# A change to a kernel

A Trainium2 kernel in raw Bass. Each change is traced through the code before it is run; then its result is given, and at the end why.

## The inputs

From the reference program:

~~~python
D_MODEL = 1024
BATCH = 1
SEQ = 512
DEPTH = 2
GRID_W = 64
CTX_LEN = 256
N_MIXERS = 2
BLK = 128
WINDOW = 128
ROPE_BASE = 10000.0
EPS = 1e-6
NEG_INF = -1e30
A_HEADS = 16
A_KV_HEADS = 4
A_GROUP = A_HEADS // A_KV_HEADS
A_HEAD_DIM = 64
A_WIDTH = A_HEADS * A_HEAD_DIM
A_KV_WIDTH = A_KV_HEADS * A_HEAD_DIM
A_IN = A_WIDTH + 2 * A_KV_WIDTH + A_WIDTH
B_HEADS = 16
B_NOPE = 64
B_ROPE = 32
B_V = 64
B_Q_RANK = 256
B_KV_RANK = 128
B_WIDTH = B_HEADS * B_V
B_IN = B_Q_RANK + B_KV_RANK + B_ROPE + B_WIDTH
CHUNK = 64
HEAD_DIM = 64
ROPE_THETA = 10000.0
A_Q_HEADS = (D_MODEL // 2) // HEAD_DIM
A_KV_HEADS_2 = A_Q_HEADS // 4
A_WINDOW = 128
A_PREV_CHUNKS = A_WINDOW // CHUNK
B_KEY_DIM = 128
B_VAL_DIM = 128
B_HEADS_2 = (D_MODEL // 2) // B_VAL_DIM
B_BLOCK = 32
C_HEADS = D_MODEL // HEAD_DIM
C_PREV_CHUNKS = 8
REL_CLIP = 128
D_FF = 2816
CONV_WIDTH = 3
A_Q_DIM = A_Q_HEADS * HEAD_DIM
A_KV_DIM = A_KV_HEADS_2 * HEAD_DIM
B_QK_DIM = B_HEADS_2 * B_KEY_DIM
ODD_IN = 3 * C_DIM
def setup_inputs(seed=0):
    out = dict(first_inputs(seed))
    for name, value in second_inputs(seed + 1).items():
        if name != "x":
            out[name + "_2"] = value
    return out
def setup_inputs(seed=0):
    import zlib
    import numpy as np
    out = dict(_drawn_inputs(seed))
    spreads = {}
    factors = {'norm_g_0': 4.621,
     'a_sinks_0': 8.0,
     'norm_g_1': 7.003,
     'b_q_norm_1': 8.0,
     'b_kv_norm_1': 4.59,
     'even_sinks_2': 8.0,
     'hgrn_norm_w_2': 3.477,
     'ffn_conv_b_2': 3.54}
    for name, (base, spread) in spreads.items():
        noise = np.random.default_rng([zlib.crc32(name.encode()), seed]).standard_normal(out[name].shape)
        drawn = base * np.exp(spread * noise) if base else spread * noise
        out[name] = __import__('jax').numpy.asarray(drawn.astype(out[name].dtype))
    for name, factor in factors.items():
        out[name] = (out[name] * factor).astype(out[name].dtype)
    return out
~~~

## The kernel

This version passes the check below. Parts that the changes do not touch are left out, as marked.

~~~python
from contextlib import ExitStack
import numpy as np
import concourse.bass as bass
from concourse import mybir
F32 = mybir.dt.float32
BF16 = mybir.dt.bfloat16
F32R = mybir.dt.float32r
U8 = mybir.dt.uint8
U32 = mybir.dt.uint32
ALU = mybir.AluOpType
ACT = mybir.ActivationFunctionType
AX_X = mybir.AxisListType.X
P = 128
D = 1024
KC = D // P
S = 512
C = 256
R = S + C
NT = S // P
# ... lines 20 to 41 left out
class Signal:
    def __init__(self, sem, name, values, final):
        self.sem, self.name, self.values, self.final, self.n = sem, name, values, final, 0
    def mark(self, *key):
        self.n += 1
        self.values[(self.name, key)] = self.n
        return self.sem, 1
    def __getitem__(self, key):
        key = key if isinstance(key, tuple) else (key,)
        if self.final:
            return self.sem, self.values[(self.name, key)]
        return self.sem, self.values.get((self.name, key), 1)
def build(nc, d, out, band_dram, values, final):
    ctx = ExitStack()
    with ctx:
        def sb(name, shape, dt=F32):
            return ctx.enter_context(nc.sbuf_tensor(name, shape, dt))
        def signal(name):
            return Signal(ctx.enter_context(nc.semaphore(name)), name, values, final)
        ps = ctx.enter_context(nc.psum_tensor("ps", [P, 8, 512], F32))
# ... lines 62 to 75 left out
        GB = over("GB", 0, 5120)
# ... lines 77 to 107 left out
        ctx.enter_context(nc.sbuf_tensor("regions", [P, max(overlays)], F32))
# ... lines 109 to 117 left out
        rotm = sb("rotm", [P, 2, P])
# ... lines 119 to 171 left out
        def rows(name, w, c0, n):
# ... lines 173 to 240 left out
        def ahead(act, key, more):
            upto = min(split_at[key] + more, len(split_keys) - 1)
            while split_done[0] <= upto:
                k = split_keys[split_done[0]]
                if split_done[0] >= SPLIT:
                    act.wait_ge(*grouped[values.get(("last use", split_keys[split_done[0] - SPLIT]), ())])
# ... lines 247 to 253 left out
        def claim(pe, b, *next_readers):
            for sgn, key in readers[b]:
                pe.wait_ge(*sgn[key])
            readers[b] = list(next_readers)
            return ps[:, b, :]
        def lin_bank(key):
            b = LIN[turn["lin"] % len(LIN)]
            turn["lin"] += 1
            values[("bank", key)] = b
            return b
# ... lines 264 to 268 left out
        def bank(key):
            return ps[:, values.get(("bank", key), 0), :]
# ... lines 271 to 281 left out
        def norm_square(act, st, k, src, rows):
            if k >= 2:
                act.wait_ge(*statted[st, k - 2])
            nc.scalar.activation(SQ[:, k % 2, 0:rows], src, ACT.Square).then_inc(*squared.mark(st, k))
# ... lines 286 to 303 left out
                nc.tensor.matmul(ps[:, values[("bank", "warm")], :], identb[:, :], maskb[:, :], start=True, stop=True)
# ... lines 305 to 314 left out
        def norm_spread(pe, st, nt, *next_readers):
            pe.wait_ge(*diag_made[st])
            for a, n in [(0, min(nt, 4))] + ([(4, nt - 4)] if nt > 4 else []):
                b = lin_bank(("rinv", st, a))
                claim(pe, b, *next_readers)
                for i in range(n):
                    ins = nc.tensor.matmul(ps[:, b, i * P:(i + 1) * P], STAT[:, 1, a + i:a + i + 1].to_broadcast([P, P]),
# ... lines 322 to 325 left out
        def score_span(A, r, i):
            tl = A["jobs"][r]["tiles"][i]
            n = 2 * (A["at"](r, i) % 2)
            return ps[:, n:n + 2, :].rearrange("p a b -> p (a b)")[:, tl["off"]:tl["off"] + tl["n"] * P]
        def att_scores(pe, A, r, i):
# ... lines 331 to 333 left out
            for b in (n, n + 1):
                claim(pe, b, (exp_made, (A["name"], r, i)))
# ... lines 336 to 338 left out
            for c0, w, lhs, rhs in job["tiles"][i]["parts"]:
                c0 += job["tiles"][i]["off"]
                banks.setdefault(n + c0 // 512, []).append((c0, w, lhs, rhs))
            for bk, ms in banks.items():
                for q, (c0, w, lhs, rhs) in enumerate(ms):
                    ins = nc.tensor.matmul(ps[:, bk, c0 % 512:c0 % 512 + w], lhs, rhs,
                                           start=(q == 0), stop=(q == len(ms) - 1), skip_group_check=True)
            ins.then_inc(*scores_made.mark(A["name"], r, i))
        def att_max(dve, A, r, i):
# ... lines 348 to 356 left out
            nc.vector.tensor_scalar(nb, MX[:, t % 4:t % 4 + 1], -A["scale"],
                                    NSINK[:, job["sink"]:job["sink"] + 1], ALU.mult, ALU.min)\
# ... lines 359 to 366 left out
            nc.scalar.activation(PB[:, t % 4, 0:job["tiles"][i]["n"] * P], score_span(A, r, i), ACT.Exp,
                                 bias=NB[:, r % 4, i:i + 1], scale=A["scale"], accum_out=SUM[:, r % 4, i:i + 1])\
# ... lines 369 to 373 left out
        def att_rcp(dve, A, r):
# ... lines 375 to 377 left out
            if A["jobs"][r]["sink"] is not None:
                dve.wait_ge(*sink_made[A["name"], r])
                chain(dve, dve_step, nc.vector.tensor_tensor(SUM[:, a:a + 2, 0:nq], SUM[:, a:a + 2, 0:nq],
                                                             ESK[:, a:a + 2, 0:nq], ALU.add))
            nc.vector.reciprocal(RCP[:, a:a + 2, 0:nq], SUM[:, a:a + 2, 0:nq]).then_inc(*rcp_made.mark(A["name"], r))
        def att_spread(pe, A, r):
            key = ("bc", A["name"], r)
            b = t_bank(key)
            claim(pe, b, (bc_made, (A["name"], r)))
            pe.wait_ge(*rcp_made[A["name"], r])
            for i in range(A["jobs"][r]["nq"]):
                for h in (r - 1, r):
                    p0 = HD * (h % 2)
                    ins = nc.tensor.matmul(ps[p0:p0 + HD, b, i * P:(i + 1) * P],
# ... lines 392 to 394 left out
        def att_spread_keep(act, A, r):
# ... lines 396 to 399 left out
            nc.scalar.activation(A["bc"][:, 0:w], bank(("bc", A["name"], r))[:, 0:w], ACT.Copy)\
                .then_inc(*bc_made.mark(A["name"], r))
        def att_turn(pe, A, r, i):
            t = A["at"](r, i)
            pe.wait_ge(*exp_made[A["name"], r, i])
            for g, (first, blks, eng) in enumerate(A["jobs"][r]["tiles"][i]["lots"]):
                key = (A["name"], r, i, g)
                b = t_bank(("t",) + key)
                claim(pe, b, (pt_dve if eng == "dve" else pt_act, key))
                for q in range(len(blks)):
                    ins = nc.tensor.transpose(ps[:, b, q * P:(q + 1) * P],
                                              PB[:, t % 4, (first + q) * P:(first + q + 1) * P], ident[:, :])
                ins.then_inc(*turned.mark(*key))
        def att_keep(eng_name, A, r, i):
            for g, (first, blks, eng) in enumerate(A["jobs"][r]["tiles"][i]["lots"]):
# ... lines 415 to 423 left out
                src = bank(("t",) + key)[:, 0:len(blks) * P].rearrange("p (b q) -> p b q", q=P)
# ... lines 425 to 428 left out
        def att_pv(pe, A, r, q0, q1):
            n = len(A["jobs"][r]["pv"])
            if q0 == 0:
                claim(pe, 7, (o_made, (A["name"], A["jobs"][r]["pair"])))
# ... lines 433 to 436 left out
            for q in range(q0, q1):
                for h in (r - 1, r):
# ... lines 439 to 441 left out
                    ins = nc.tensor.matmul(ps[p0:p0 + HD, 7, a:z], v, PT[at][:, blk, q0_ + a:q0_ + z], start=(q == 0),
# ... lines 443 to 491 left out
        def att_pool(pool, A):
            for t in range(A["steps"]):
                if t in A["spread_at"]:
# ... lines 495 to 497 left out
                    nc.gpsimd.tensor_tensor(g, g, A["bc"][:, 0:g.shape[-1]], ALU.mult)\
# ... lines 499 to 570 left out
        def rope_products(dve, key, src, cos, sin, n, swap):
# ... lines 572 to 574 left out
            nc.vector.tensor_tensor(TMP[0:kp, 3, 0:n], src, cos, ALU.mult).then_inc(*dve_out.mark("cosed", *key))
            dve.wait_ge(*dve_out[("swapped",) + key])
            nc.vector.tensor_tensor(TMP[0:kp, 2, 0:n], TMP[0:kp, 2, 0:n], sin, ALU.mult)\
                .then_inc(*dve_out.mark("sinned", *key))
        def rope_sum(dve, key, dsts, n):
            dve.wait_ge(*dve_out[("sinned",) + key])
            for dst, p0, p1 in dsts:
                ins = nc.vector.tensor_tensor(dst, TMP[p0:p1, 2, 0:n], TMP[p0:p1, 3, 0:n], ALU.add)
# ... lines 583 to 607 left out
        e_i = part(15872, 2048).rearrange("p (t n) -> p t n", n=S)
# ... lines 609 to 623 left out
        def a_jobs():
            jobs = []
            for m in range(8):
                for seg in ("lat", "ctx"):
                    for hh in range(2):
# ... lines 629 to 632 left out
                        if seg == "lat":
                            for i in range(NT):
                                q = a_q2[m % 2][:, hh, i * P:(i + 1) * P]
                                lo, hi = max(i - 1, 0), min(i + 2, NT)
# ... lines 637 to 646 left out
                            pv += [(b, max(b - 1, 0) * P, min(b + 2, NT) * P, v(b)) for b in range(NT)]
# ... lines 648 to 661 left out
        def a_keep(dve, job, r):
# ... lines 663 to 666 left out
            chain(dve, dve_step, nc.vector.tensor_tensor(g, ps[:, 7, 0:nr], g, ALU.mult))
            two_parts(dve, a_oh[:, m, r0:r0 + nr], a_ol[:, m, r0:r0 + nr], g, ("A", (m, seg)))
        fill_at = {int(2.6 * f): f for f in range(len(fillers) + 1)}
        def a_fill_pe(pe, t):
# ... lines 671 to 673 left out
            if r and r % KC == 0:
                l, g, _ = fillers[r - KC]
                b = t_bank(("mods", l, g))
                claim(pe, b, (dve_out, ("mod", l, g)))
                pe.wait_ge(*dve_out["mrow", r - 1])
                for h in range(2):
                    ins = nc.tensor.matmul(ps[:, b, 8 * h:8 * h + 8], MROW[:, h * P:(h + 1) * P], sel8[:, :],
                                           start=True, stop=True)
                ins.then_inc(*grouped.mark("mods", l, g))
            if r < len(fillers):
                key = ("ada",) + fillers[r]
                b = t_bank(key)
                claim(pe, b, (dve_out, ("mrow", r)))
                landed_wait(pe, key)
                w, k = raw_slot(key), fillers[r][2]
                for j in range(4):
                    ins = nc.tensor.matmul(ps[32 * j:32 * j + 32, b, 0:256], SIL[:, k, :],
# ... lines 691 to 693 left out
        def a_fill_dve(dve, t):
# ... lines 695 to 697 left out
            if r and r % KC == 0:
                l, g, _ = fillers[r - KC]
                dve.wait_ge(*grouped["mods", l, g])
                src = bank(("mods", l, g))[:, 0:16].rearrange("p (h j s) -> p j h s", h=2, s=2)
                at = VCOL[f"ada_b_{l}"] + 8 * g
                for j in range(2):
                    ins = nc.vector.tensor_tensor(
                        MODS[:, l, 8 * g:8 * g + 8, j].rearrange("p (j h) -> p j h", h=2), src[:, :, :, j],
                        COL[:, at:at + 8].rearrange("p (j h) -> p j h", h=2), ALU.add)
                ins.then_inc(*dve_out.mark("mod", l, g))
            if r < len(fillers):
                key = ("ada",) + fillers[r]
                dve.wait_ge(*grouped[key])
                if fillers[r][2] == 0:
                    if r:
                        dve.wait_ge(*grouped["mods", *fillers[r - KC][:2]])
                    ins = nc.vector.tensor_copy(MROW[:, :], bank(key)[:, 0:256])
                else:
                    dve.wait_ge(*dve_out["mrow", r - 1])
                    ins = nc.vector.tensor_tensor(MROW[:, :], MROW[:, :], bank(key)[:, 0:256], ALU.add)
# ... lines 718 to 725 left out
        def b_jobs():
            jobs = []
            for m in range(16):
                p0 = HD * (m % 2)
                tiles = []
                for i in range(NT):
# ... lines 732 to 736 left out
                jobs.append({"nq": NT, "tiles": tiles, "pv": pv, "sink": None, "p0": p0, "pair": (m // 2, "lat")})
# ... lines 738 to 740 left out
        def b_keep(dve, job, r):
            g = b_gate(job)
            dve.wait_ge(*gated["B", r])
            nc.vector.tensor_tensor(g, ps[:, 7, :], g, ALU.mult).then_inc(*o_made.mark("B", job["pair"]))
        def b_prep_pe(pe, m, i):
            if i == 0:
                b = t_bank(("bq", m))
                claim(pe, b, (act_out, ("raw", "bq", m)))
                for k in range(2):
                    ins = nc.tensor.matmul(ps[0:96, b, :], b_uq[:, k, m * 96:(m + 1) * 96], b_cq[:, k, :],
                                           start=(k == 0), stop=(k == 1))
                ins.then_inc(*grouped.mark("bq", m))
            elif i < 3:
                a, n = ((0, S), (S, C))[i - 1]
                b = t_bank(("bk", m, a))
                claim(pe, b, (act_out, ("bk", m, a)))
                nc.tensor.matmul(ps[0:HD, b, 0:n], b_ukv[:, m * P:m * P + HD], b_ckv[:, a:a + n],
                                 start=True, stop=True).then_inc(*grouped.mark("bk", m, a))
        def b_prep_act(act, m, i):
            if i == 0:
# ... lines 761 to 763 left out
                nc.scalar.activation(b_raw[0:96, m % 2, :], bank(("bq", m))[0:96, :], ACT.Copy, scale=96 ** -0.5)\
                    .then_inc(*act_out.mark("raw", "bq", m))
            elif i < 3:
# ... lines 767 to 770 left out
                nc.scalar.activation(b_k[0:HD, m % 2, a:a + n], bank(("bk", m, a))[0:HD, 0:n], ACT.Copy)\
# ... lines 772 to 787 left out
        def e_jobs():
            jobs = []
            for m in range(4):
                for hh in range(2):
# ... lines 792 to 794 left out
                    for i in range(NT):
# ... lines 796 to 802 left out
                    for b in range(NT):
                        pv += [(b, b * P, (b + 1) * P, v(b))]
                        if b + 1 < NT:
                            pv += [(b, (b + 1) * P, (b + 2) * P, v(b))]
                    jobs.append({"nq": NT, "tiles": tiles, "pv": pv, "sink": 16 + 2 * m + hh, "p0": p0,
                                 "pair": (m, "lat")})
            return jobs
        def scaled_parts(dve, name, job, r, hi, lo):
            dve.wait_ge(*bc_made[name, r])
            chain(dve, dve_step, nc.vector.tensor_tensor(OT, ps[:, 7, :], BC, ALU.mult))
# ... lines 813 to 818 left out
        def o_jobs():
            jobs = []
            for m in range(16):
                p0 = HD * (m % 2)
                tiles = []
                for i in range(NT):
# ... lines 825 to 828 left out
                pv = [(b, b * P, S, o_v[:, b, m * HD:(m + 1) * HD]) for b in range(NT)]
                jobs.append({"nq": NT, "tiles": tiles, "pv": pv, "sink": None, "p0": p0, "pair": (m // 2, "lat")})
# ... lines 831 to 859 left out
        def o_wait(pe, r, i):
            if i == 0:
                pe.wait_ge(*pool_out["band low", r])
# ... lines 863 to 870 left out
        def sync_program(sp):
# ... lines 872 to 874 left out
            sp.wait_ge(consts_in, 16 * values.get("nconst", 1))
            for k in range(8):
                sp.dma_start(ada0(k), d["ada_w_0"][k * P:(k + 1) * P, 0:2 * D]).then_inc(ada_in[k // 2], 16)
            for n, (key, src, kc, w, _) in enumerate(panels):
                if n >= RAW:
# ... lines 880 to 882 left out
                    else:
                        sp.wait_ge(*grouped[values.get(("last use", last[0]), ())])
# ... lines 885 to 887 left out
            for t in range(NT):
                sp.dma_start(out[0, t * P:(t + 1) * P, :], OUTB[:, t * D:(t + 1) * D]).then_inc(stored, 16)
            sp.wait_ge(stored, 16 * NT)
        def gpsimd_program(pool):
# ... lines 892 to 901 left out
            nc.gpsimd.tensor_copy(ext[:, 0:384], ext[:, 384:385].to_broadcast([16, 384]))\
                .then_inc(*pool_out.mark("ext"))
            pool.wait_ge(*pool_out["ext"])
# ... lines 905 to 908 left out
            pool.wait_ge(*dve_out["roped", "aq", 7])
            pool.dma_start(ROPE[:, :, :], d["k_rope_b"]).then_inc(rope_in[1], 16)
            split_low(pool, ("a_o", 7))
            pool.wait_ge(*x_made["ao", 7, "ctx"])
            pool.dma_start(b_ukv, d["b_w_ukv_1"]).then_inc(heads_in, 16)
            pool.dma_start(b_uq, d["b_w_uq_1"].rearrange("(k p) n -> p k n", p=P)).then_inc(heads_in, 16)
            split_low(pool, ("b_g", 7))
            att_pool(pool, ATT_B)
            pool.wait_ge(*dve_out["roped", "bq", 15])
# ... lines 918 to 924 stand in the diff
            pool.wait_ge(*split_lo[("o_q", 7),])
            for m in range(16):
                if m >= 2:
                    pool.wait_ge(*scores_made["O", m - 2, 3])
                pool.dma_start(o_band[:, m % 2, :], band_row(m)).then_inc(band_in[m % 2], 16)
                pool.wait_ge(band_in[m % 2], 16 * (m // 2 + 1))
                nc.gpsimd.memset(o_band[64:P, m % 2, 448:512], NEG).then_inc(*pool_out.mark("band", m))
                pool.wait_ge(*pool_out["band", m])
                nc.gpsimd.tensor_copy(o_bh[:, m % 2, :], o_band[:, m % 2, :]).then_inc(*pool_out.mark("band high", m))
                pool.wait_ge(*pool_out["band high", m])
                nc.gpsimd.tensor_tensor(o_bl[:, m % 2, :], o_band[:, m % 2, :], o_bh[:, m % 2, :].bitcast(F32),
                                        ALU.subtract).then_inc(*pool_out.mark("band low", m))
                pool.wait_ge(*pool_out["band low", m])
# ... lines 938 to 949 left out
        def tensor_program(pe):
            pe.wait_ge(consts_in, 16 * values.get("nconst", 1))
            pe.wait_ge(*const_made["o3"])
            pe.wait_ge(*dve_out["vr_zero"])
            claim(pe, 7, (dve_out, ("cols",)))
            for t, vs in enumerate(VEC_TILES):
                k = sum(n for _, n in vs)
                ins = nc.tensor.transpose(ps[:, 7, t * P:t * P + k], VR[0:k, t, :], ident[0:k, 0:k])
            ins.then_inc(*vec_turned.mark(0))
            pe.wait_ge(rows_in, 16 * 6)
            for t in range(6):
                for hf in range(2):
                    b = lin_bank(("xt", t, hf))
                    claim(pe, b, (act_out if hf else dve_out, ("xt", t, hf)))
                    for c in range(4):
                        ins = nc.tensor.transpose(ps[:, b, c * P:(c + 1) * P],
# ... lines 966 to 969 left out
            claim(pe, lin_bank("ada0"), (act_out, ("mrow0",)))
            for k in range(8):
                if k % 2 == 0:
                    pe.wait_ge(ada_in[k // 2], 32)
                for g in range(4):
                    ins = nc.tensor.matmul(ps[32 * g:32 * g + 32, values[("bank", "ada0")], :], SIL[:, k, :],
# ... lines 976 to 981 left out
            claim(pe, 7, (dve_out, ("modcols",)))
            pe.wait_ge(*act_out["mrow0"])
            for c in range(4):
                ins = nc.tensor.matmul(ps[:, 7, 8 * c:8 * c + 8], mrow0[:, c * P:(c + 1) * P], sel8[:, :],
# ... lines 986 to 1003 left out
            for t in range(NT):
                for hf in range(2):
                    b = lin_bank(("out", t, hf))
                    claim(pe, b, (act_out if hf else dve_out, ("out", t)))
                    for c in range(4):
                        ins = nc.tensor.transpose(ps[:, b, c * P:(c + 1) * P],
# ... lines 1010 to 1018 left out
        def lin(pe, stage, key, m, h_, segs, *reader_of, ready=None, split=True):
# ... lines 1020 to 1025 left out
            for name, r0, nr in segs:
                gk = (stage, m, name)
                b = lin_bank(gk)
                claim(pe, b, *[f(m, name) for f in reader_of])
                if ready:
                    for k in range(8):
                        pe.wait_ge(*ready(k))
                        if split:
                            ins = split_product(ps[:, b, 0:nr], lambda k: (wh[:, k, :], wl[:, k, :]), h_(r0, nr), [k],
                                                k == 0, k == 7)
                        else:
                            ins = nc.tensor.matmul(ps[:, b, 0:nr], w[:, k, :], h_(r0, nr)(k), start=(k == 0), stop=(k == 7))
                elif split:
                    ins = split_product(ps[:, b, 0:nr], lambda k: (wh[:, k, :], wl[:, k, :]), h_(r0, nr), range(8))
                else:
                    for k in range(8):
                        ins = nc.tensor.matmul(ps[:, b, 0:nr], w[:, k, :], h_(r0, nr)(k), start=(k == 0), stop=(k == 7))
# ... lines 1043 to 1045 left out
        def lin_pair(pe, two, h_, segs, ready):
            outs = []
            for stage, key, m, reader_of in two:
                pe.wait_ge(*split_lo[key,])
                for name, r0, nr in segs:
                    b = lin_bank((stage, m, name))
                    claim(pe, b, reader_of(m, name))
                    outs.append((stage, key, m, name, r0, nr, b))
            for k in range(8):
                pe.wait_ge(*ready(k))
                for stage, key, m, name, r0, nr, b in outs:
                    wh, wl = parts_of(key)
                    ins = split_product(ps[:, b, 0:nr], lambda k: (wh[:, k, :], wl[:, k, :]), h_(r0, nr), [k],
# ... lines 1059 to 1063 left out
        def lin_rows(pe, stage, name, c, nn, tiles, reader):
            for t in tiles:
                claim(pe, lin_bank((stage, t)), reader(t))
            for hf in range(2):
# ... lines 1068 to 1070 left out
                for t in tiles:
                    b = values[("bank", (stage, t))]
                    hs = h_at(t * P, P)
                    ins = split_product(ps[:, b, 0:nn], lambda k: hs(4 * hf + k), lambda k: (wh[:, k, :], wl[:, k, :]),
# ... lines 1075 to 1100 left out
        def mixer_b_pe(pe):
# ... lines 1102 to 1118 left out
            for t in range(6):
                for hf in range(2):
                    b = lin_bank(("bv", t, hf))
                    claim(pe, b, (act_out if hf else dve_out, ("bv", t, hf)))
                    nc.tensor.matmul(ps[:, b, :], b_ckv[:, t * P:(t + 1) * P], wkv[:, hf * 8:hf * 8 + 8, HD:P],
# ... lines 1124 to 1138 left out
        def even_pe(pe):
# ... lines 1140 to 1149 left out
            for i in range(2):
                lin_rows(pe, f"ei{i}", "e_i", i, 256, range(4), lambda t: (act_out, (f"ei{i}", t)))
# ... lines 1152 to 1167 left out
        g_vb = GB[:, 0:1024].rearrange("p (b n) -> p b n", n=512)
        g_ke = GB[:, 1024:1536].rearrange("p (t n) -> p t n", n=P)
# ... lines 1170 to 1173 left out
        def hgrn_pe(pe):
            for n in range(4):
                b = lin_bank(("ket", n))
                claim(pe, b, (act_out, ("ket", n)))
                pe.wait_ge(*dve_out["ke", n])
                for t in range(NT):
                    ins = nc.tensor.transpose(ps[:, b, t * P:(t + 1) * P], e_f[:, n, t * P:(t + 1) * P], ident[:, :])
                ins.then_inc(*grouped.mark("ket", n))
                b = lin_bank(("gs", n))
                claim(pe, b, (dve_out, ("gs", n)))
                pe.wait_ge(*dve_out["kd", n])
                pe.wait_ge(*dve_out["qd", n])
                for t in range(NT):
                    ins = nc.tensor.matmul(ps[:, b, t * P:(t + 1) * P], e_kd[:, n, t * P:(t + 1) * P],
# ... lines 1188 to 1199 stand in the diff
                        norm_spread(pe, f"g{n - 1}", 4, (dve_out, ("hg_n", n - 1)))
                claim(pe, 7, (dve_out, ("go", n)))
                pe.wait_ge(*dve_out["gs", n])
                for t in range(NT):
                    nc.tensor.matmul(ps[:, 7, t * P:(t + 1) * P], e_i[:, t, n * P:(n + 1) * P], g_s[:, t, :],
                                     start=(t == 0), stop=False, skip_group_check=True)
                for t in range(NT):
                    pe.wait_ge(*dve_out["st", n, t])
                    for b4 in range(4):
                        b = 4 * t + b4
                        ins = nc.tensor.matmul(ps[:, 7, b * 32:(b + 1) * 32], g_st[:, b, :],
# ... lines 1211 to 1215 left out
        def ffn_pe(pe, l):
            before, after = ("s02", "s03") if l == 0 else ("s12", "s13")
            for what, i in ffn_order():
# ... lines 1219 to 1228 left out
                for m in range(8):
# ... lines 1230 to 1232 left out
                    b = lin_bank(gk)
                    claim(pe, b, (dve_out, ("part", l, i, m)))
                    for k in range(n):
# ... lines 1236 to 1238 left out
                        ins = split_product(ps[:, b, :], lambda k: (wh[:, k, :], wl[:, k, :]),
# ... lines 1240 to 1258 left out
        def copy_out(act, dst, key, done, func=ACT.Copy, scale=1.0, src=None):
            act.wait_ge(*grouped[key])
            nc.scalar.activation(dst, src if src is not None else bank(key)[:, 0:dst.shape[-1]], func, scale=scale)\
                .then_inc(*act_out.mark(*done))
        def scalar_program(act):
# ... lines 1264 to 1274 left out
            load(rotm[:, :, :], d["k_rot"])
# ... lines 1276 to 1281 left out
            values["nconst"] = nconst[0]
# ... lines 1283 to 1288 left out
            for t in range(6):
                act.wait_ge(*x_turned[t, 1])
                nc.scalar.activation(XC[:, 4:8, t * P:(t + 1) * P],
                                     bank(("xt", t, 1)).rearrange("p (c q) -> p c q", q=P), ACT.Copy)\
# ... lines 1293 to 1297 left out
            nc.scalar.activation(mrow0, bank("ada0"), ACT.Copy).then_inc(*act_out.mark("mrow0"))
# ... lines 1299 to 1302 left out
            for m in range(2):
                copy_out(act, raw[m % 2], ("ak", m, "lat"), ("raw", "ak", m))
                act.wait_ge(*grouped["ak", m, "ctx"])
                src = bank(("ak", m, "ctx"))
# ... lines 1307 to 1341 left out
            nc.scalar.activation(raw[0][96:P, :], bank(("kr", 0, "lat"))[96:P, :], ACT.Copy)\
                .then_inc(*act_out.mark("kr", "lat"))
            act.wait_ge(*grouped["kr", 0, "ctx"])
            for j in range(2):
                ins = nc.scalar.activation(b_k[64:96, j, S:R], bank(("kr", 0, "ctx"))[96:P, 0:C], ACT.Copy)
# ... lines 1347 to 1391 left out
            for i in range(2):
                ahead(act, ("e_i", i, 0), 2)
                for t in range(4):
                    copy_out(act, e_i[:, t, i * 256:(i + 1) * 256], (f"ei{i}", t), (f"ei{i}", t))
                ahead(act, ("e_i", i, 1), 3)
# ... lines 1397 to 1426 left out
            for t in range(NT):
                act.wait_ge(*x_turned["out", t, 1])
                nc.scalar.activation(OUTB[:, t * D + 512:(t + 1) * D], bank(("out", t, 1)), ACT.Copy)\
# ... lines 1430 to 1441 left out
        def high_parts(act, st, shift=None, l=None):
# ... lines 1443 to 1451 left out
            for n in range(4):
                act.wait_ge(*dve_out["f", n])
                nc.scalar.activation(e_f[:, n, :], e_f[:, n, :], ACT.Ln).then_inc(*act_out.mark("lf", n))
            for n in range(4):
                act.wait_ge(*dve_out["lc", n])
                nc.scalar.activation(e_qb[:, n, :], e_cum[:, n, :], ACT.Exp).then_inc(*act_out.mark("ec", n))
                nc.scalar.activation(e_kd[:, n, :], e_cum[:, n, :], ACT.Exp, scale=-1.0).then_inc(*act_out.mark("enc", n))
                nc.scalar.activation(e_f[:, n, :], e_f[:, n, :], ACT.Exp).then_inc(*act_out.mark("elc", n))
        def hgrn_act(act):
            for n in range(4):
                act.wait_ge(*grouped["ket", n])
                if n >= 1:
                    act.wait_ge(*grouped["gd", n - 1, 3])
                nc.scalar.activation(g_ke[:, :, :], bank(("ket", n)).rearrange("p (t n) -> p t n", n=P), ACT.Copy)\
                    .then_inc(*act_out.mark("ket", n))
                if n:
                    hgrn_square(act, n - 1)
            hgrn_square(act, 3)
        def hgrn_square(act, n):
            norm_act(act, f"g{n}", 1, lambda k: g_o, lambda k: dve_out["go", n], S)
            norm_sqrt(act, f"g{n}", 1, 4)
        def ffn_act(act, l):
            after = "s03" if l == 0 else "s13"
            ahead(act, ("up_u", l, 0), 2)
            def gelu(m):
# ... lines 1477 to 1485 left out
            for what, i in ffn_order():
                if what == "up":
# ... lines 1488 to 1490 left out
                    nc.scalar.activation(f_u[:, i % 2, :], bank((f"u{l}", i, "lat")), ACT.Copy)\
# ... lines 1492 to 1502 left out
        def vector_program(dve):
# ... lines 1504 to 1507 left out
            for t, vs in enumerate(VEC_TILES):
                k = sum(n for _, n in vs)
                ins = nc.vector.tensor_copy(COL[:, t * P:t * P + k], ps[:, 7, t * P:t * P + k])
            ins.then_inc(*dve_out.mark("cols"))
            dve.wait_ge(*dve_out["cols"])
            dve.wait_ge(consts_in, 16 * values.get("nconst", 1))
            nc.vector.tensor_copy(identb[:, :], ident[:, :])
            nc.vector.tensor_copy(flip[:, :], rotm[:, 1, :]).then_inc(*dve_out.mark("flip"))
            nc.vector.tensor_copy(maskb[:, :], maskf).then_inc(*dve_out.mark("masks"))
            nc.vector.tensor_copy(hmask[:, :], HM[:, :]).then_inc(*dve_out.mark("hmask"))
            nc.vector.tensor_scalar(NSINK[:, :], SINK[:, :], -1.0, None, ALU.mult).then_inc(*dve_out.mark("nsink"))
# ... lines 1519 to 1523 left out
            for t in range(6):
                dve.wait_ge(*x_turned[t, 0])
                nc.vector.tensor_copy(XC[:, 0:4, t * P:(t + 1) * P],
                                      bank(("xt", t, 0)).rearrange("p (c q) -> p c q", q=P))\
# ... lines 1528 to 1530 left out
            src = ps[:, 7, 0:32].rearrange("p (c g j) -> p g c j", g=4, j=2)
            for j in range(2):
                ins = nc.vector.tensor_tensor(
                    MODS[:, 0, 0:16, j].rearrange("p (g c) -> p g c", c=4), src[:, :, :, j],
                    COL[:, VCOL["ada_b_0"]:VCOL["ada_b_0"] + 16].rearrange("p (g c) -> p g c", c=4), ALU.add)
# ... lines 1536 to 1554 left out
            nc.vector.tensor_tensor(TMP[96:P, 2, :], TMP[96:P, 2, :], ROPE[96:P, 1, :], ALU.mult)
            chain(dve, dve_step, nc.vector.tensor_tensor(TMP[96:P, 3, :], raw[0][96:P, :], ROPE[96:P, 0, :], ALU.mult))
            for j in range(2):
                ins = nc.vector.tensor_tensor(b_k[64:96, j, 0:S], TMP[96:P, 2, :], TMP[96:P, 3, :], ALU.add)
            ins.then_inc(*dve_out.mark("krs"))
            norm_recip(dve, "nkv", 6)
            for a, n in ((0, S), (S, C)):
                dve.wait_ge(*rinv_made["nkv", a // P])
                ins = nc.vector.scalar_tensor_tensor(b_ckv[:, a:a + n], b_ckv[:, a:a + n], col("b_kv_norm_1", 0),
                                                     bank(("rinv", "nkv", a // P))[:, 0:n], ALU.mult, ALU.mult)
# ... lines 1565 to 1568 left out
            for k in range(2):
                nc.vector.scalar_tensor_tensor(b_cq[:, k, :], b_cq[:, k, :], col("b_q_norm_1", k),
                                               bank(("rinv", "nq", 0)), ALU.mult, ALU.mult)\
                    .then_inc(*dve_out.mark("cqn", k))
            for t in range(6):
                dve.wait_ge(*grouped["bv", t, 0])
                nc.vector.tensor_copy(b_v[:, t, 0:512], bank(("bv", t, 0))).then_inc(*dve_out.mark("bv", t, 0))
# ... lines 1576 to 1581 left out
            for k in range(8):
                nc.vector.scalar_tensor_tensor(XC[:, k, 0:S], XC[:, k, 0:S], col("final_g", k),
                                               bank(("rinv", "nf", 0)), ALU.mult, ALU.mult)\
# ... lines 1585 to 1592 left out
            for i in range(4):
                for t in range(4):
                    dve.wait_ge(*grouped[f"ov{i}", t])
                    nc.vector.tensor_copy(o_v[:, t, i * 256:(i + 1) * 256], bank((f"ov{i}", t))[:, 0:256])\
# ... lines 1597 to 1605 left out
            for t in range(NT):
                dve.wait_ge(*x_turned["out", t, 0])
                nc.vector.tensor_copy(OUTB[:, t * D:t * D + 512], bank(("out", t, 0))).then_inc(*dve_out.mark("out", t))
        def residual(dve, st, segs, l):
            for m in range(8):
                for j, (s, r0, nr) in enumerate(segs):
                    dve.wait_ge(*grouped[st, m, s])
                    nc.vector.scalar_tensor_tensor(XC[:, m, r0:r0 + nr], bank((st, m, s))[:, 0:nr],
                                                   MODS[:, l, 16 + m, j:j + 1], XC[:, m, r0:r0 + nr], ALU.mult, ALU.add)\
                        .then_inc(*(x_made.mark(st, m, s) if len(segs) == 2 else x_made.mark(st, m)))
        def gains(dve, l):
            chain(dve, dve_step, nc.vector.tensor_scalar(GS[:, :, :], MODS[:, l, 8:16, :], 1.0, None, ALU.add))
            for j in range(2):
                ins = nc.vector.tensor_tensor(GS[:, :, j], GS[:, :, j],
                                              COL[:, VCOL[f"norm_g_{l}"]:VCOL[f"norm_g_{l}"] + 8], ALU.mult)
            ins.then_inc(*dve_out.mark("modb", l))
            dve.wait_ge(*dve_out["modb", l])
        def normed_parts(dve, st, l=None, w=None):
            dve.wait_ge(*rinv_made[st, 0 if l is None else 4])
            segs = LAT if l is None else BOTH
            for k in range(9):
                if k < 8:
                    if k >= 2:
                        dve.wait_ge(*h_made[st, k - 2])
                    for j, (s, r0, nr) in enumerate(segs):
                        gain = col("norm_w_2", 8 * w + k) if l is None else GS[:, k, j:j + 1]
                        ins = nc.vector.scalar_tensor_tensor(SQ[:, k % 2, r0:r0 + nr], XC[:, k, r0:r0 + nr], gain,
                                                             bank(("rinv", st, 4 * j))[:, 0:nr], ALU.mult, ALU.mult)
                    ins.then_inc(*dve_out.mark("scaled", st, k))
                if k >= 1:
                    q = k - 1
                    dve.wait_ge(*act_out["hh", st, q])
                    for j, (s, r0, nr) in enumerate(segs):
# ... lines 1639 to 1641 left out
                        else:
                            ins = nc.vector.scalar_tensor_tensor(lo, t, MODS[:, l, q, j:j + 1], hi.bitcast(F32),
                                                                 ALU.add, ALU.subtract)
                    ins.then_inc(*h_made.mark(st, q))
        def keep_y(dve, st, key):
            for m in range(8):
                dve.wait_ge(*grouped[key(m)])
                nc.vector.tensor_copy(y_of[st][:, m, :], bank(key(m))).then_inc(*dve_out.mark("y", st, m))
        def add_y(dve, st, w):
            dve.wait_ge(*rinv_made[st, 0])
            for k in range(9):
                if k < 8:
                    nc.vector.scalar_tensor_tensor(y_of[st][:, k, :], y_of[st][:, k, :], col("norm_w_2", 8 * w + k),
                                                   bank(("rinv", st, 0)), ALU.mult, ALU.mult)\
                        .then_inc(*dve_out.mark("ynormed", st, k))
                if k >= 1:
                    dve.wait_ge(*dve_out["ynormed", st, k - 1])
                    nc.vector.tensor_tensor(XC[:, k - 1, 0:S], XC[:, k - 1, 0:S], y_of[st][:, k - 1, :], ALU.add)\
# ... lines 1660 to 1665 left out
        def even_dve(dve):
# ... lines 1667 to 1672 left out
            chain(dve, dve_step, nc.vector.tensor_tensor(LB[:, 0, :], LB[:, 1, :], LB[:, 2, :], ALU.add))
            chain(dve, dve_step, nc.vector.reciprocal(LB[:, 3, :], LB[:, 0, :]))
            chain(dve, dve_step, nc.vector.tensor_tensor(LB[:, 4, :], LB[:, 1, :], LB[:, 3, :], ALU.mult))
            chain(dve, dve_step, nc.vector.tensor_scalar(LB[:, 5, :], LB[:, 4, :], -1.0, 1.0, ALU.mult, ALU.add))
            for n in range(4):
                dve.wait_ge(*act_out["ef", n])
                nc.vector.tensor_scalar(e_f[:, n, :], e_f[:, n, :], LB[:, 5, n:n + 1], LB[:, 4, n:n + 1],
                                        ALU.mult, ALU.add).then_inc(*dve_out.mark("f0", n))
                dve.wait_ge(*dve_out["f0", n])
                nc.vector.tensor_scalar(e_kk[:, n, :], e_f[:, n, :], -1.0, 1.0, ALU.mult, ALU.add)\
                    .then_inc(*dve_out.mark("f", n))
            for n in range(4):
                dve.wait_ge(*act_out["lf", n])
                nc.vector.tensor_tensor_scan(e_cum[:, n, :], scan_mask[:, :], e_f[:, n, :], 0.0, ALU.mult, ALU.add)\
# ... lines 1687 to 1692 left out
            for n in range(4):
# ... lines 1694 to 1697 left out
                nc.vector.tensor_tensor(e_qb[:, n, :], bank(("eqb", n, "lat")), e_qb[:, n, :], ALU.mult)\
                    .then_inc(*dve_out.mark("qd", n))
                dve.wait_ge(*act_out["elc", n])
                nc.vector.tensor_tensor(e_kd[:, n, :], e_kd[:, n, :], e_kk[:, n, :], ALU.mult)\
                    .then_inc(*dve_out.mark("kd", n))
                nc.vector.tensor_tensor(e_f[:, n, :], e_f[:, n, :], e_kk[:, n, :], ALU.mult)\
# ... lines 1704 to 1708 left out
        def hgrn_dve(dve):
# ... lines 1710 to 1712 left out
            for n in range(4):
                for t in range(NT):
                    if t == 0:
# ... lines 1716 to 1718 left out
                        for tt in range(NT):
                            ins = nc.vector.copy_predicated(g_s[:, tt, :], hmask[:, :],
                                                            bank(("gs", n))[:, tt * P:(tt + 1) * P])
                        ins.then_inc(*dve_out.mark("gs", n))
                        chain(dve, dve_step, nc.vector.memset(g_st[:, 0, :], 0.0))
                    if t >= 1:
                        states(dve, n, t - 1)
                    if n and t == 1:
                        norm_recip(dve, f"g{n - 1}", 4)
                    if n and t == 2:
                        hgrn_gated(dve, n - 1)
                states(dve, n, 3)
                dve.wait_ge(*grouped["go", n])
# ... lines 1732 to 1747 stand in the diff
                                           ALU.mult, ALU.mult).then_inc(*dve_out.mark("hg_n", n))
            dve.wait_ge(*dve_out["hg_n", n])
            chain(dve, dve_step, nc.vector.tensor_tensor(g_rec, g_rec, e_gb[:, n, :], ALU.mult))
            two_parts(dve, e_oh[1][:, n, :], e_ol[1][:, n, :], g_rec, ("hg", n))
        def states(dve, n, t):
            dve.wait_ge(*grouped["gd", n, t])
            for b4 in range(4):
                b = 4 * t + b4
                if b == 15:
                    ins.then_inc(*dve_out.mark("st", n, t))
                    dve.wait_ge(*dve_out["st", n, t])
                    return
                ins = nc.vector.scalar_tensor_tensor(g_st[:, b + 1, :], g_st[:, b, :], blk_decay[:, n, b:b + 1],
                                                     bank(("gd", n, t))[:, b4 * P:(b4 + 1) * P], ALU.mult, ALU.add)
                if b4 == 3:
                    ins.then_inc(*dve_out.mark("st", n, t))
                    dve.wait_ge(*dve_out["st", n, t])
                elif b != 14:
                    chain(dve, dve_step, ins)
        def ffn_dve(dve, l):
            cw, cb = f"conv_w{l}", "ffn_conv_b_2"
            y = y_of["s03" if l == 0 else "s13"]
            def conv(m):
                u, c = f_u[:, m % 2, :], f_c[:, m % 2, :]
                dve.wait_ge(*act_out["u", l, m])
                if m >= 2:
                    dve.wait_ge(*act_out["gelu", l, m - 2])
                chain(dve, dve_step, nc.vector.tensor_scalar(c, u, col(cw, 44 + m), col(cb, 22 * l + m),
                                                             ALU.mult, ALU.add))
                chain(dve, dve_step, nc.vector.scalar_tensor_tensor(c[:, 1:S], u[:, 0:S - 1], col(cw, 22 + m),
                                                                    c[:, 1:S], ALU.mult, ALU.add))
                nc.vector.scalar_tensor_tensor(c[:, 2:S], u[:, 0:S - 2], col(cw, m), c[:, 2:S],
                                               ALU.mult, ALU.add).then_inc(*dve_out.mark("conv", l, m))
            def gate(m):
                dve.wait_ge(*act_out["gelu", l, m])
                dve.wait_ge(*grouped[f"v{l}", m, "lat"])
                nc.vector.tensor_tensor(f_e[:, m % 2, :], bank((f"v{l}", m, "lat")), f_e[:, m % 2, :],
                                        ALU.mult).then_inc(*dve_out.mark("prod", l, m))
# ... lines 1786 to 1789 left out
            for what, i in ffn_order():
# ... lines 1791 to 1795 left out
                for m in range(8):
                    dve.wait_ge(*grouped[f"down{l}", i, m])
                    src = bank((f"down{l}", i, m))
                    if i == 0:
                        ins = nc.vector.tensor_copy(y[:, m, :], src)
                    else:
                        dve.wait_ge(*dve_out["part", l, i - 1, m])
                        ins = nc.vector.tensor_tensor(y[:, m, :], src, y[:, m, :], ALU.add)
# ... lines 1804 to 1843 left out
    at = E_ORDER[p % 64] % 32
# ... lines 1845 to 1882 left out
def program(nc, arrays, values, final):
# ... lines 1884 to 1886 left out
    build(nc, d, out, band, values, final)
def kernel(**inputs):
# ... lines 1889 to 1891 left out
    values = {}
    for final in (False, True):
        nc = bacc.Bacc("TRN2", target_bir_lowering=False, num_devices=1)
        program(nc, arrays, values, final)
    r = run(nc, [{f"in_{n}": v for n, v in arrays.items()}], core_ids=[0])
    return r.results[0]["out_0"]
~~~

## The check

Each version is built for the chip and then run in the instruction-level simulator with its race detector on. The run must end, and the outputs must be finite and agree with the reference within bounds. A version can fail by a data race, a semaphore race, a deadlock, NaN or inf, wrong values, a read of memory that it has not written, or a refusal by the build. The simulator fills memory that was never written with NaN and refuses most reads of bytes that still belong to an earlier tile.

## Change 1, to the kernel above

~~~diff
--- before.py
+++ after.py
@@ -918,7 +918,6 @@
             pool.dma_start(ROPE[:, :, :], d["k_rope_e"]).then_inc(rope_in[2], 16)
             split_low(pool, ("e_gb", 3))
             pool.wait_ge(*o_made["E", (3, "lat")])
-            hgrn_values(pool)
             split_low(pool, ("down", 0, 2, 7))
             pool.wait_ge(ext_in, 32)
             split_low(pool, ("o_q", 7))
@@ -1188,12 +1187,18 @@
                                            e_qb[:, n, t * P:(t + 1) * P], start=True, stop=True)
                 ins.then_inc(*grouped.mark("gs", n))
                 pe.wait_ge(*act_out["ket", n])
+                if n == 0:
+                    for i in range(2):
+                        pe.wait_ge(*act_out[f"ei{i}", 3])
                 for t in range(NT):
                     b = lin_bank(("gd", n, t))
                     claim(pe, b, (dve_out, ("st", n, t)))
-                    pe.wait_ge(*pool_out["vb", n, t])
-                    nc.tensor.matmul(ps[:, b, :], g_ke[:, t, :], g_vb[:, t % 2, :], start=True, stop=True)\
-                        .then_inc(*grouped.mark("gd", n, t))
+                    for q in range(4):
+                        rows = slice(32 * q, 32 * q + 32)
+                        ins = nc.tensor.matmul(ps[:, b, q * P:(q + 1) * P], g_ke[rows, t, :],
+                                               e_i[rows, t, n * P:(n + 1) * P], start=True, stop=True,
+                                               tile_position=(32 * q, 0))
+                    ins.then_inc(*grouped.mark("gd", n, t))
                     if n and t == 1:
                         norm_stats(pe, f"g{n - 1}", 1, 4, 2)
                     if n and t == 2:
@@ -1732,16 +1737,6 @@
                 nc.vector.tensor_copy(g_o, ps[:, 7, :]).then_inc(*dve_out.mark("go", n))
             norm_recip(dve, "g3", 4)
             hgrn_gated(dve, 3)
-        def hgrn_values(pool):
-            for n in range(4):
-                for t in range(NT):
-                    pool.wait_ge(*act_out[f"ei{n // 2}", t])
-                    if n or t >= 2:
-                        pool.wait_ge(*(grouped["gd", n, t - 2] if t >= 2 else grouped["gd", n - 1, t + 2]))
-                    for b in range(4):
-                        ins = nc.gpsimd.tensor_scalar(g_vb[:, t % 2, b * P:(b + 1) * P], e_i[:, t, n * P:(n + 1) * P],
-                                                      rotm[:, 0, b:b + 1], None, ALU.mult)
-                    ins.then_inc(*pool_out.mark("vb", n, t))
         def hgrn_gated(dve, n):
             dve.wait_ge(*rinv_made[f"g{n}", 0])
             nc.vector.scalar_tensor_tensor(g_rec, g_o, col("hgrn_norm_w_2", n), bank(("rinv", f"g{n}", 0)),
~~~

### Trace

1. Hunks in order.
   - Hunk 1 drops the `hgrn_values(pool)` call between the wait on `o_made["E", (3, "lat")]` and `split_low(pool, ("down", 0, 2, 7))`.
   - Hunk 2 alters `hgrn_pe`. It adds waits on `act_out["ei0", 3]` and `act_out["ei1", 3]` at n == 0 and drops the wait on `pool_out["vb", n, t]`. One K=128, N=512 product becomes four K=32, N=128 products at `tile_position=(32 * q, 0)`. They read `g_ke` and `e_i` and write four column ranges of one bank.
   - Hunk 3 deletes the function `hgrn_values`, the printed writer of `g_vb` and producer of the `vb` marks.

2. What did the old product compute? GpSimd wrote `g_vb[:, t % 2, b * P:(b + 1) * P]` as `e_i[:, t, n * P:(n + 1) * P]` times `rotm[:, 0, b:b + 1]`, a per-partition factor. The bank then held, in columns 128b to 128b+127, the sum over tokens of `g_ke` times the masked value. The new product sums only partitions 32q to 32q+31 into columns 128q onwards. They agree if column b of the mask is 1 on partitions 32b to 32b+31 and 0 elsewhere. The constant's builder is left out.

   The consumer fixes the meaning. `states` takes b = 4t + b4 and reads columns `b4 * P:(b4 + 1) * P`, and the output product reads tokens `b * 32:(b + 1) * 32` with `g_st[:, b, :]`. With `B_BLOCK = 32`, block b4 of tile t is exactly rows 32·b4 to 32·b4+31 of the transposed `g_ke`. The mask that serves this recurrence is the contiguous block mask, so the values correspond.

3. Shapes by hand, n=0, t=0, q=0: the stationary operand is `g_ke[0:32, 0, :]`, [32,128]. The moving operand is `e_i[0:32, 0, 0:128]`, [32,128]. The output is `ps[:, b, 0:128]`, [128,128].
   - Middle trip n=2, t=1, q=2: rows 64:96, value columns 256:384, bank columns 256:384.
   - Last trip n=3, t=3, q=3: rows 96:128, value columns 384:512, bank columns 384:512. `e_i` has n=S=512 columns and four tiles, so all indices are inside.

   Both inputs start at partition 32q and the output at 0, which gives position (32q, 0). That matches the Trainium skill's rule in "TensorE: Matmul & The Clock Gate" that the tile position follows the operands' start partitions at 0/32/64/96.

4. Are the operand types legal together? `g_ke` is cut from `GB`. `e_i` comes from `part(15872, 2048)`, whose definition is left out; 2048 elements viewed as 4 by 512 fit an fp32 region. `e_i` is already a PE operand against `g_s` in the kept product. Nothing printed casts either one. No type mismatch is visible.

5. Does each `start=True` destroy a neighbour's result? It clears the `has_written` bits of the whole 2 KiB bank on the written quadrants, but not the data. q=1 clears the bits of columns 0:128 and leaves the sums there. No later product accumulates onto these columns: each range has one product with start and stop set. The data survives for `states`.

6. Who orders `e_i` before its first new PE read? ScalarE writes it with `copy_out(act, e_i[:, t, i * 256:(i + 1) * 256], (f"ei{i}", t), ...)` for t = 0..3 and i = 0, 1. Marks `("ei0", 3)` and `("ei1", 3)` follow the other writes of their groups, and ScalarE is strict FIFO with marks attached to the activations. A wait on both values covers all eight writes. At n=1..3 PE has passed those waits already. The later `go` product reading `e_i[:, t, n * P:(n + 1) * P]` also comes after them in PE's stream, so dropping `vb` removes nothing it needed.

7. Can the new waits deadlock? ScalarE makes the `ei` marks after `lin_rows` has grouped those products, which PE issues in `even_pe`. They do not depend on `gd`. The old path required the same marks through GpSimd. No cycle appears.

8. Does `g_ke` get overwritten while the four products read it? ScalarE refills it after `act.wait_ge(*grouped["gd", n - 1, 3])`. For n=1 that is `("gd", 0, 3)`, now attached to q=3 of t=3. The skill states that MATMULs complete in program order, concurrent row tiles included, so q=0..2 are done when q=3 signals. The mark still counts once per (n, t), and `grouped` numbering stays consistent. DVE's `states` waits on the same value before it reads the bank.

9. Is the bank free before q=0? `claim(pe, b, (dve_out, ("st", n, t)))` waits for the previous reader. At b=15, `states` marks `("st", 3, 3)` on an earlier instruction and never reads column group 3 for t=3; the unused range is harmless. Semaphore waits precede all four products in PE order.

10. Could the four products collide with one another? They use different row tiles and one bank over all quadrants. "PSUM — Partial Sum Buffer" says that different row tiles may not access one bank at the same time, and that such pairs raise a collision at four or more fp32 columns. Here each has 128 columns, with no semaphore between q and q+1. On silicon this is a genuine hazard. The check, though, is the instruction-level simulator with its race detector. The products stand on one engine's queue and write disjoint columns, so no bytes overlap. Whether the detector treats row tiles of one queue as unordered is not shown; this stays the open risk.

11. Does removing the GpSimd work leave a wait without a producer? The printed consumer of `pool_out["vb", ...]` was the PE line now removed. Other `pool_out` keys are renumbered by `values` in both builds. The constant `rotm` is still loaded, and `rotm[:, 1, :]` still feeds `flip`.

12. GpSimd now reaches `split_low(pool, ("down", 0, 2, 7))` sooner. Did `hgrn_values` hold it back for something? The body of `split_low` is left out. The split ring is guarded in `ahead` by the last-use wait, `act.wait_ge(*grouped[...])`, on the ScalarE side. Slot reuse is thus not visibly tied to `vb`. The first band DMA still waits on `split_lo[("o_q", 7),]`.

13. Does the local name `rows` break anything? It shadows the outer `rows(name, w, c0, n)` inside `hgrn_pe` only. No printed line there calls the function, and `q` and `b` are reassigned before each use. The `g_vb` view stays defined but unread, so no unwritten memory is touched.

14. Weighing: values, waits, marks, shapes and tile positions all close. The riskiest new access is the write of four row tiles into one bank. By bytes it is closed by the disjoint `ps[:, b, q * P:(q + 1) * P]`; by bank rule only PE's order stands behind it. If that rule is enforced, the failure is a bank conflict, met at n=0, t=0. The forecast leans to a pass, with B as the main alternative.

Verdict before the run: it passes the check (chance of passing: 64 in 100).

### Result

The version failed with a data race.

~~~text
PsumBankConflict: PSUM bank conflict (core 0): PE WRITE(ps) and the earlier PE WRITE(ps) both use PSUM bank 6, partitions 0-31, and nothing orders them: the earlier instruction is PE instruction #4934 and engine PE is only synchronized with PE instructions through #4929. PSUM collision: two Tensor Engine matmuls from different row tiles (stationary operands at SBUF partitions 0 and 32, tiling mode 32x128) write the same PSUM bank quadrant (partitions 0-127 and 0-127) without ordering. The PE array runs different row tiles of one tiling mode concurrently; on trn2 this is NRT error 1004 (PSUM_COLLISION) at 4 or more fp32 columns per matmul and silently wrong sums at 1-2 columns.
Prior Instruction I-6843 :  PE Matmult wait:S[bc_made]>=28 out=[dt.float32@ps_set+3072:[[4096, 128], [1, 128]]] in=[dt.float32@ARENA_set+15872:[[18688, 32], [1, 128]], dt.float32@GB_set+1024:[[5120, 32], [1, 128]]] start_tensor_calc=True stop_tensor_calc=True tile_size=(32, 128) tile_position=(0, 0) 
Current Instruction I-6844 :  PE Matmult out=[dt.float32@ps_set+3200:[[4096, 128], [1, 128]]] in=[dt.float32@ARENA_set+613888:[[18688, 32], [1, 128]], dt.float32@GB_set+164864:[[5120, 32], [1, 128]]] start_tensor_calc=True stop_tensor_calc=True tile_size=(32, 128) tile_position=(32, 0) 
~~~

## Trying a fix

Step 10 already found this: I-6843 (tile_position (0, 0)) and I-6844 (tile_position (32, 0)) write bank 6 at offsets 3072 and 3200 without ordering. A repair needs completion waits or an explicit drain between the four row tiles, or separate banks, which would change every `states` read.

~~~diff
--- before.py
+++ after.py
@@ -1199,4 +1199,7 @@
                                                e_i[rows, t, n * P:(n + 1) * P], start=True, stop=True,
                                                tile_position=(32 * q, 0))
+                        if q < 3:
+                            ins.then_inc(*grouped.mark("gd part", n, t, q))
+                            pe.wait_ge(*grouped["gd part", n, t, q])
                     ins.then_inc(*grouped.mark("gd", n, t))
                     if n and t == 1:
~~~

Each of q=1..3 now starts only after PE has seen its predecessor's completion, so no two row tiles write the bank unordered. The next t takes another bank from `lin_bank`, and `claim` waits for that bank's previous reader. The 48 added `grouped` marks are numbered in both builds and come from earlier PE products, so they cannot deadlock. Remaining risks are the higher semaphore count and a left-out ordering that `hgrn_values` gave GpSimd. The fault itself looks closed; a pass is likely. Chance of passing: 84 in 100.

The patched version passed the check.

The pass confirms that completion waits between the row tiles clear the conflict, and that neither the 48 extra `grouped` marks nor the missing `hgrn_values` breaks the check; the patched version was not run on a chip. The patch cures the fault. GpSimd's masking stays removed, but the four row tiles of a tile t can no longer overlap in the array. No other printed place splits K over row tiles within one bank.

## Why change 1 failed

The deciding rule is in "PSUM — Partial Sum Buffer": different row tiles may not write one PSUM bank and quadrant at the same time, whatever the columns. Before the change one K=128 product filled each bank, so there was no second row tile. The kernel would fail on a chip too: the page measured error 1004 at 4 or more fp32 columns per matmul, and each product here has 128.

The trace in hindsight. Step 10 stated the rule, even "with no semaphore between q and q+1", and then set it aside: "The products stand on one engine's queue and write disjoint columns, so no bytes overlap." That sentence is true of the bytes, but the forecast of a pass then rested on a detector that compares bytes and trusts PE's queue, which the step itself left open. The check's list names a data race without limiting it to overlapping bytes, and the skill page rules by bank and quadrant. The four `tile_position=(32 * q, 0)` writes to one `b` showed the fault before the run.

Step 14 says that the waits close, though none stood between the row tiles. It names the bank rule, yet ranks as an alternative a conflict that every pass of the loop can meet.

Step 8's completion order is sound for the `g_ke` refill, but in-order completion does not stop overlap in time. Step 9's "Semaphore waits precede all four products" orders them against earlier readers, not against one another.

To carry over. Where matmuls run as row tiles at different `tile_position` rows, as when a full-K matmul is split, check that no two unordered row tiles of one tiling mode write the same PSUM bank and quadrant; disjoint columns and PE queue order do not separate them.
